# A change to a kernel

A Trainium2 kernel in raw Bass. Each change is traced through the code before it is run; then its result is given, and at the end why.

## The inputs

From the reference program:

~~~python
D_MODEL = 1024
BATCH = 1
SEQ = 256
DEPTH = 2
CTX_LEN = 256
GRID_W = 64
N_MIXERS = 2
N_LAYERS_A = (DEPTH + 1) // 2
N_LAYERS_B = DEPTH // 2
BRANCH_WIDTH = D_MODEL
DA_HEAD_DIM = 64
DA_HEADS = BRANCH_WIDTH // (2 * DA_HEAD_DIM)
DA_QK_WIDTH = DA_HEADS * 2 * DA_HEAD_DIM
DA_IN_WIDTH = 2 * DA_QK_WIDTH + 2 * BRANCH_WIDTH
GQ_HEAD_DIM = 128
GQ_HEADS = BRANCH_WIDTH // GQ_HEAD_DIM
GQ_KV_HEADS = 2
GQ_Q_WIDTH = GQ_HEADS * GQ_HEAD_DIM
GQ_KV_WIDTH = GQ_KV_HEADS * GQ_HEAD_DIM
GQ_IN_WIDTH = GQ_Q_WIDTH + 2 * GQ_KV_WIDTH + BRANCH_WIDTH
ROPE_THETA = 10000.0
Q_BLOCK = 128
NORM_EPS = 1e-6
DEPTH_2 = 1
CHUNK = 64
HEAD_DIM = 64
MIX_WIDTH = D_MODEL
A_WIDTH = MIX_WIDTH // 2
B_WIDTH = MIX_WIDTH - A_WIDTH
A_HEADS = A_WIDTH // HEAD_DIM
B_HEADS = B_WIDTH // HEAD_DIM
KV_LATENT = 128
IDX_HEADS = 4
IDX_DIM = 32
TOPK_MAX = 256
NUM_BUCKETS = 32
MAX_DISTANCE = 128
ROPE_BASE = 10000.0
RMS_EPS = 1e-6
GN_EPS = 1e-5
IN_WIDTH = sum(IN_SIZES)
_drawn_inputs = setup_inputs
def setup_inputs(seed=0):
    out = dict(first_inputs(seed))
    for name, value in second_inputs(seed + 1).items():
        if name != "x":
            out[name + "_2"] = value
    return out
def setup_inputs(seed=0):
    import zlib
    import numpy as np
    out = dict(_drawn_inputs(seed))
    spreads = {}
    factors = {'b_qk_g': 3.729,
     'q_norm_w_2': 8.0,
     'k_norm_w_2': 8.0,
     'kv_norm_w_2': 8.0,
     'rel_bias_2': 14.674,
     'ret_gn_w_2': 103.063,
     'ret_gn_b_2': 93.225,
     'norm2_w_2': 13.773}
    for name, (base, spread) in spreads.items():
        noise = np.random.default_rng([zlib.crc32(name.encode()), seed]).standard_normal(out[name].shape)
        drawn = base * np.exp(spread * noise) if base else spread * noise
        out[name] = __import__('jax').numpy.asarray(drawn.astype(out[name].dtype))
    for name, factor in factors.items():
        out[name] = (out[name] * factor).astype(out[name].dtype)
    return out
~~~

## The kernel

This version passes the check below. Parts that the changes do not touch are left out, as marked.

~~~python
import math
from contextlib import ExitStack
import concourse.bass as bass
from concourse import mybir
F32 = mybir.dt.float32
F32R = mybir.dt.float32r
ALU = mybir.AluOpType
ACTF = mybir.ActivationFunctionType
AX_X = mybir.AxisListType.X
P = 128
D = 1024
KT = D // P
XT = 2
NT = 4
COLS = 512
HALF_KT = 4
RING = 3
HEADS = 8
# ... lines 19 to 26 left out
INADMISSIBLE = -3.0e38
C_SILU, C_PRE, C_N1, C_N2, C_ADAB, C_KV, N_COLS = 0, 16, 32, 40, 48, 96, 97
class Sequence:
    def __init__(self, moved):
        self.moved, self.count, self.last = moved, {}, None
    def note(self, ins, sem):
        self.count[sem.name] = self.count.get(sem.name, 0) + 1
        self.last = (sem, self.count[sem.name])
    def freed(self, ins, name):
        self.last = self.moved(name)
# ... lines 37 to 59 left out
def banks_plan():
    order = {b: [] for b in range(8)}
    place = {}
    def put(name, bank):
        place[name] = (bank, len(order[bank]))
        order[bank].append(name)
# ... lines 66 to 96 left out
    put(("mod1",), 6)
    put(("gate1", 0, 0), 7)
    put(("gate1", 0, 1), 6)
    for c in range(2):
        for s in range(2):
            put(("gate0", s, c), 6 + s)
# ... lines 103 to 106 left out
    for c in range(3):
        for t in gemm_tiles("in1", c):
            put(("turn1", c, t), 2 + t)
    for p in range(XT * HEADS):
        put(("s1", p), 2 + p % 2)
        put(("t1", p), 6)
        put(("pv1", p), 7)
# ... lines 114 to 117 left out
    units("in2", range(6))
    for t in range(XT):
        put(("turn_c", t), 4 + t)
    for t in range(XT):
        for i in range(4):
            put(("idx", t, i), 2 + i)
    for t in range(XT):
        put(("latent", t), 6 + t)
        put(("turn_qa", t), 2 + t)
    put(("bias",), 5)
    for t in range(XT):
# ... lines 129 to 141 stand in the diff
    units("out2", range(2))
    norm("norm3")
    for t in range(XT):
        for c in range(2):
            put(("down", t, c), 2 * t + c)
    for j in range(FFN_STEPS):
        for t in range(XT):
            put(("gu", j, t), 4 + t)
            put(("turn_h", j, t), 6 + t)
    return place
def block_kernel(nc, a, out):
    halves = halves_plan()
    half_no = {key: g for g, key in enumerate(halves)}
    place = banks_plan()
    ctx = ExitStack()
    with ctx:
        def sb(name, shape, dt=F32):
            return ctx.enter_context(nc.sbuf_tensor(name, shape, dt))
        def sem(name):
            return ctx.enter_context(nc.semaphore(name))
        xs = sb("xs", [P, NT, D])
# ... lines 163 to 175 left out
        sc = sb("sc", [P, 8, COLS])
# ... lines 177 to 196 left out
        ss = sb("ss", [P, 256])
# ... lines 198 to 208 left out
        qaT = q_flat[:, 0:1024].rearrange("p (b n) -> p b n", b=4)
        qbT = q_flat[:, 1024:2048].rearrange("p (b n) -> p b n", b=4)
        kbT = q_flat[:, 2048:3072].rearrange("p (b n) -> p b n", b=4)
        kaT = q_flat[:, 3072:3328]
# ... lines 213 to 215 left out
        biasm = kT[:].rearrange("p h n -> p (h n)").rearrange("p (h t k) -> p t h k", h=HEADS, t=XT)
# ... lines 217 to 226 left out
        score = gate0[:, 1, 0:COLS].rearrange("p (t k) -> p t k", t=XT)
        taken = gate0[:, 1, COLS:D].rearrange("p (t k) -> p t k", t=XT)
# ... lines 229 to 237 left out
        psum = ctx.enter_context(nc.psum_tensor("psum", [P, 8, COLS], F32))
        toep_dram = nc.dram_tensor("toep_scratch", (HEADS, COLS), F32, kind="Internal").ap()
        landed = [sem(f"raw_landed{i}") for i in range(RING)]
        s_whi, s_wlo, s_wused = sem("w_hi_ready"), sem("w_lo_ready"), sem("w_first_half_used")
        full = [sem(f"bank{b}_full") for b in range(8)]
        free = [sem(f"bank{b}_free") for b in range(8)]
        s_v, s_a, s_g = sem("vector_seq"), sem("scalar_seq"), sem("pool_seq")
        s_cin, s_xin, s_par, s_par1, s_par2 = sem("consts_in"), sem("x_in"), sem("params_in"), sem("ada1_params_in"), sem("block2_in")
        s_cst = sem("cstat_ready")
        s_mod = sem("mod_rows_ready")
        s_silu = sem("silu_exp")
        s_silu_v = sem("silu_cols")
        s_xn, s_h, s_act = sem("xn_ready"), sem("act_hi_ready"), sem("act_ready")
        s_rot, s_attn = sem("rot_ready"), sem("attn_in_ready")
        s_mx, s_ex, s_comb, s_pt = sem("max_ready"), sem("exp_ready"), sem("probs_ready"), sem("probsT_ready")
        s_tanh, s_sq = sem("tanh_ready"), sem("square_sum_ready")
        s_powin, s_powout = sem("mean_ready"), sem("rstd_ready")
        s_tok = sem("gated_ready")
        s_rinv = sem("rinv_ready")
        s_lamin, s_lamout = sem("lambda_sums"), sem("lambda_exps")
        s_toep, s_toepw, s_toepr, s_idx = sem("toep_ready"), sem("toep_written"), sem("toep_read"), sem("idx_relu_ready")
        s_store = sem("stored")
        s_outr = sem("out_ready")
# ... lines 261 to 266 stand in the diff
        N_CIN = 8
        N_PAR, N_LATE = 3, 10
        mrow1 = act_lo_f32[:, 0:3 * D]
        mrow0g = gate0[:, 0, :]
        k_flat = kT[:].rearrange("p h n -> p (h n)")
        ss_norm = {("norm0", t): t for t in range(NT)}
        ss_norm.update({("norm1", t): 4 + t for t in range(NT)})
        ss_norm.update({("norm2", t): 8 + t for t in range(XT)})
        ss_norm.update({("norm3", t): 10 + t for t in range(XT)})
        ss_post = {("out0", t): 12 + 2 * t for t in range(NT)}
        ss_post.update({("out1", t): 20 + 2 * t for t in range(XT)})
        ss_lat, ss_ka = 24, 26
        def half_src(stage, c, h):
            rows = slice(h * HALF_KT * P, (h + 1) * HALF_KT * P)
            def cut(w, lo, n):
                return w[rows, lo:lo + n].rearrange("(k p) n -> p k n", p=P)
# ... lines 283 to 294 left out
            if stage == "out2":
                return [cut(a["w_out_2"][0], c * COLS, COLS)]
            if stage == "gu":
# ... lines 298 to 317 left out
                key = (stage, c, 1) if stage == "gu" else (stage, c, gemm_tiles(stage, c)[-1])
# ... lines 319 to 352 left out
        def bank(name, n=COLS):
# ... lines 354 to 405 left out
        def bank_full(name):
            return full[place[name][0]]
        def bank_free(name):
            return free[place[name][0]]
        def finished(name):
            b, n = place[name]
            return full[b], n + 1
        def moved(name):
            b, n = place[name]
            return free[b], n + 1
        def tile_cols(t, n=1):
            return slice(t * P, (t + n) * P)
# ... lines 418 to 448 left out
        def _(pe):
            def begin(name):
                b, n = place[name]
                if n:
                    pe.wait_ge(free[b], n)
                return psum[:, b, :]
# ... lines 455 to 466 left out
            def gemm_unit(stage, c, t, parts=(0, 1)):
# ... lines 468 to 471 left out
                for h in parts:
                    pe.wait_ge(s_wlo, g0 + h + 1)
                    hi, lo = w_view(w_hi, g0 + h), w_view(w_lo, g0 + h)
                    for kk in range(HALF_KT):
# ... lines 476 to 480 left out
                        mm = pe.matmul(o[:, 0:n], x_lo, hi[:, kk, :], start=False, stop=(k == KT - 1))
                    if h == 0 and t == (gemm_tiles(stage, c)[-1] if stage != "gu" else XT - 1):
# ... lines 483 to 485 left out
            def ada_half(stage, c, h):
# ... lines 487 to 491 left out
                for kk in range(HALF_KT):
                    k = h * HALF_KT + kk
                    pe.matmul(o, cstat[:, k, :], hi[:, kk, :], start=(k == 0), stop=False)
                    mm = pe.matmul(o, cstat[:, k, :], lo[:, kk, :], start=False, stop=(k == KT - 1))
# ... lines 496 to 499 left out
            def mod_columns(l):
                rows = mrow if l == 0 else mrow1
# ... lines 502 to 504 left out
                for blk in range(2 * KT):
                    mm = pe.matmul(o[:, 2 * blk:2 * blk + 2], rows[:, blk * P:(blk + 1) * P], sel[:, :, 0],
                                   start=True, stop=True)
                mm.then_inc(bank_full((f"mod{l}",)), 1)
            def gate_row(l, s, c):
                rows = mrow1[:, 2 * D:3 * D] if l else mrow0g
# ... lines 511 to 515 left out
            def norm(stage):
                for t in range(norm_tiles[stage]):
                    pe.wait_ge(s_xn, xn_base[stage] + t + 1)
                for k in range(KT):
                    o = begin((stage, k))
                    for t in range(norm_tiles[stage]):
                        mm = pe.transpose(o[:, tile_cols(t)], xn[:, t, k * P:(k + 1) * P], ident[:])
                    mm.then_inc(bank_full((stage, k)), 1)
            def to_feature(stage, tiles, src):
                for t in (range(tiles) if isinstance(tiles, int) else tiles):
                    pe.wait_ge(s_tok, tok_base[stage] + t + 1)
                    for h in range(2):
                        o = begin((stage, t, h))
                        for i in range(HALF_KT):
                            k = h * HALF_KT + i
                            mm = pe.transpose(o[:, tile_cols(i)], src[:, t, k * P:(k + 1) * P], ident[:])
                        mm.then_inc(bank_full((stage, t, h)), 1)
            def turn(name, blocks=4):
                pe.wait_ge(s_rot, rot_no[name] + 1)
                o = begin(name)
                for i in range(blocks):
                    mm = pe.transpose(o[:, tile_cols(i)], rot_buf(name)[:, tile_cols(i)], ident[:])
                mm.then_inc(bank_full(name), 1)
            def turn_probs(name, src, blocks):
                o = begin(name)
                for i in range(blocks):
                    mm = pe.transpose(o[:, tile_cols(i)], src[:, tile_cols(i)], ident[:])
# ... lines 543 to 562 left out
            def scores0(p):
# ... lines 564 to 566 left out
                for s in range(2):
                    rows = slice(64 * s, 64 * s + 64)
                    o = begin(("s0", p, s))
                    pe.matmul(o[:, 0:n], qT[rows, h, tile_cols(t)], kT[rows, h, keys], start=True, stop=True).then_inc(bank_full(("s0", p, s)), 1)
            def values0(p):
# ... lines 572 to 576 left out
                for i in range(blocks):
                    mm = pe.matmul(o[:, 0:P], probs[:, tile_cols(i)], vbuf[:, NT - blocks + i, tile_cols(h)],
# ... lines 579 to 617 left out
            for c, t in units:
                pe.wait_ge(*moved(("turn1", c, t)))
            def scores1(p):
                t, h = divmod(p, HEADS)
                o = begin(("s1", p))
                pe.matmul(o, qT[:, h, tile_cols(t)], kT[:, h // 4, :], start=True, stop=True).then_inc(bank_full(("s1", p)), 1)
            def values1(p):
                t, h = divmod(p, HEADS)
                pe.wait_ge(*moved(("t1", p)))
                o = begin(("pv1", p))
                probs = sc[:, 6 + p % 2, :]
                for i in range(NT):
                    mm = pe.matmul(o[:, 0:P], probs[:, tile_cols(i)], vbuf[:, i, tile_cols(h // 4)],
                                   start=(i == 0), stop=(i == NT - 1))
                mm.then_inc(bank_full(("pv1", p)), 1)
# ... lines 633 to 635 left out
            for p in range(XT * HEADS):
                pe.wait_ge(*moved(("s1", p)))
# ... lines 638 to 653 left out
            for t in range(XT):
                pe.wait_ge(*moved(("in2", 0, t)))
                o = begin(("turn_c", t))
                for i, src in enumerate((lat, iq, ik4)):
                    mm = pe.transpose(o[:, tile_cols(i)], src[:, t, :], ident[:])
                mm.then_inc(bank_full(("turn_c", t)), 1)
            gemm_unit("in2", 1, 1)
            for t in range(XT):
                pe.wait_ge(*moved(("turn_c", t)))
            for t in range(XT):
                for i in range(4):
                    rows = slice(32 * i, 32 * i + 32)
                    o = begin(("idx", t, i))
                    pe.matmul(o[:, 0:256], iqT[rows, tile_cols(t)], ikT[rows, :], start=True, stop=True).then_inc(bank_full(("idx", t, i)), 1)
            pe.wait_ge(s_late, 16 * N_LATE)
            for t in range(XT):
                o = begin(("latent", t))
                pe.matmul(o[:, 0:P], cT[:, tile_cols(t)], w_ukv[:].rearrange("p a d -> p (a d)"),
                              start=True, stop=True).then_inc(bank_full(("latent", t)), 1)
# ... lines 673 to 676 left out
            pe.wait_ge(s_par2, 16 * 4)
            o = begin(("bias",))
            pe.matmul(o[0:HEADS, :], relb[:], onehot, start=True, stop=True).then_inc(bank_full(("bias",)), 1)
# ... lines 680 to 684 left out
            for t in range(XT):
                turn(("turn_kb", t))
                pe.wait_ge(s_ka, t + 1)
                o = begin(("turn_ka", t))
                pe.transpose(o[:, 0:P], ka2[:, t, :], ident[:]).then_inc(bank_full(("turn_ka", t)), 1)
            gemm_unit("in2", 4, 1)
            in2(5)
            for t in range(XT):
                pe.wait_ge(*moved(("turn_qb", t)))
                pe.wait_ge(*moved(("turn_kb", t)))
                pe.wait_ge(*moved(("in2", 4, t)))
            def ret_scores(h):
                rows = slice(64 * (h % 2), 64 * (h % 2) + 64)
                o = begin(("ret_s", h))
# ... lines 699 to 709 stand in the diff
                mm = pe.matmul(y_out[0][:, d], m[:, 0:P], vb[:, 0, d], start=True, stop=True)
                if h == HEADS - 1:
                    mm.then_inc(bank_full(("ret_y", 0)), 1)
                pe.matmul(y_out[1][:, d], m[:, P:256], vb[:, 0, d], start=True, stop=False)
                mm = pe.matmul(y_out[1][:, d], m[:, 256:384], vb[:, 1, d], start=False, stop=True)
                if h == HEADS - 1:
                    mm.then_inc(bank_full(("ret_y", 1)), 1)
                else:
# ... lines 718 to 733 stand in the diff
                for e in range(2):
                    for i in range(2):
                        mm = pe.matmul(o[:, 64 * e:64 * e + 64], probs[:, tile_cols(2 * e + i)], va[:, i, :],
                                       start=(i == 0), stop=(i == 1))
                mm.then_inc(bank_full(("pv2", p)), 1)
            to_feature("turn_o2", XT, mix)
            for c in range(2):
                for t in range(XT):
                    gemm_unit("out2", c, t)
            norm("norm3")
            down_out = {(t, c): begin(("down", t, c)) for t in range(XT) for c in range(2)}
            def turn_hidden(j):
                for t in range(XT):
                    pe.wait_ge(*moved(("gu", j, t)))
                    o = begin(("turn_h", j, t))
                    for i in range(2):
                        mm = pe.transpose(o[:, tile_cols(i)], sc[:, 4 + 2 * (j % 2) + t, tile_cols(i)], ident[:])
                    mm.then_inc(bank_full(("turn_h", j, t)), 1)
            def down(j):
                g = half_no[("down", j, 0)]
                pe.wait_ge(s_wlo, g + 1)
                hi, lo = w_view(w_hi, g), w_view(w_lo, g)
                for t in range(XT):
                    pe.wait_ge(*moved(("turn_h", j, t)))
                    for i in range(2):
                        k = 2 * (j % 2) + i
                        x_hi, x_lo = act_hi[:, k, tile_cols(XT + t)], act_lo[:, k, tile_cols(XT + t)]
                        for c in range(2):
# ... lines 762 to 766 left out
                            mm = pe.matmul(o, x_lo, hi[:, i, w], start=False, stop=last)
                            if last:
                                mm.then_inc(bank_full(("down", t, c)), 1)
                if not last:
                    mm.then_inc(s_wused, 1)
# ... lines 772 to 781 left out
        def _(act):
            seq = Sequence(moved)
            done_halves = [0]
            def split_through(g):
                while done_halves[0] <= min(g, len(halves) - 1):
                    n = done_halves[0]
                    act.wait_ge(landed[n % RING], landed_at[n])
                    if n >= RING:
                        act.wait_ge(*released[n - RING])
                    seq.note(act.activation(w_hi[:, n % RING, 0:half_size(n)], raw[:, n % RING, 0:half_size(n)],
                                             ACTF.Copy).then_inc(s_whi, 1), s_whi)
                    done_halves[0] += 1
            def run_chunk(stage, c, unit, before_norm=False):
                g0 = half_no[(stage, c, 0)]
                tiles = gemm_tiles(stage, c)
                for t in tiles:
                    if t == tiles[-1] and not before_norm:
                        split_through(g0 + 3)
                    unit(c, t)
                if not before_norm:
                    split_through(g0 + 4)
            def square_sum(name, src, dst_junk, accum=None):
                act.wait_ge(*seq.last)
                if accum is None:
                    ins = act.activation(dst_junk, src, ACTF.Square)
                else:
                    ins = act.activation(dst_junk, src, ACTF.Square, accum_out=accum)
                assert seq.count.get(s_sq.name, 0) == sq_no[name], name
                seq.note(ins.then_inc(s_sq, 1), s_sq)
            def norm_modulated(stage, l):
                for k in range(KT + 2):
# ... lines 813 to 821 left out
                    if k >= 2:
                        act.wait_ge(*moved((stage, k - 2)))
# ... lines 824 to 983 left out
            def exp1(p):
# ... lines 985 to 988 left out
                seq.freed(act.activation(sc[:, p % 2, :], psum[:, b, :], ACTF.Exp, bias=nmax[:, p % 2, 0:1],
                                             accum_out=rsum[:, p % 2, 0:1]).then_inc(bank_free(("s1", p)), 1), ("s1", p))
# ... lines 991 to 1014 left out
            def unit2(c, t):
                name = ("in2", c, t)
                ps = psum[:, place[name][0], :]
                if c == 0:
                    act.wait_ge(*finished(name))
                    seq.note(act.activation(iq[:, t, :], ps[:, 128:256], ACTF.Copy).then_inc(s_a, 1), s_a)
                    seq.note(act.activation(ik4[:, t, :].rearrange("p (r d) -> p r d", r=4),
                                             ps[:, 256:288].unsqueeze(1).broadcast_to((P, 4, 32)), ACTF.Copy).then_inc(s_a, 1), s_a)
                    seq.note(act.activation(iw[:, t, :], ps[:, 288:292], ACTF.Copy, scale=0.5).then_inc(s_a, 1), s_a)
                    square_sum(("lat", t), ps[:, 0:P], vecs[:], ss[:, ss_lat + t:ss_lat + t + 1])
                elif c == 1:
                    act.wait_ge(*finished(name))
                    square_sum(("qa", t), ps, sc[:, 5 + t, :])
                    if t == 0:
                        for u in range(XT):
# ... lines 1030 to 1032 left out
                            seq.note(act.activation(cT[:, tile_cols(u)], tp[:, 0:P], ACTF.Copy,
                                                     scale=cols[:, C_KV:C_KV + 1]).then_inc(s_a, 1), s_a)
                            seq.note(act.activation(iqT[:, tile_cols(u)], tp[:, P:2 * P], ACTF.Copy).then_inc(s_a, 1), s_a)
                            seq.freed(act.activation(ikT[:, tile_cols(u)], tp[:, 2 * P:3 * P], ACTF.Copy).then_inc(bank_free(nm), 1), nm)
                    else:
                        for u in range(XT):
                            for i in range(4):
                                nm = ("idx", u, i)
                                act.wait_ge(*finished(nm))
                                seq.freed(act.activation(relus[:, u, i, :], psum[:, place[nm][0], 0:256], ACTF.Relu,
                                                         scale=32.0 ** -0.5).then_inc(bank_free(nm), 1), nm)
                elif c == 2:
                    nm = ("latent", t)
                    act.wait_ge(*finished(nm))
                    square_sum(("ka", t), psum[:, place[nm][0], 0:64], vecs[:, 0:64], ss[:, ss_ka + t:ss_ka + t + 1])
                    if t == 1:
                        for u in range(XT):
                            move(qaT[:, :, tile_cols(u)], ("turn_qa", u), scale=0.125)
                elif c == 3:
                    if t == 1:
                        for u in range(XT):
                            move(qbT[:, :, tile_cols(u)], ("turn_qb", u))
                elif c == 4:
                    move(vb[:, t, :], name)
                    if t == 0:
                        for u in range(XT):
                            move(kbT[:, :, tile_cols(u)], ("turn_kb", u), scale=0.125)
                            move(kaT[:, tile_cols(u)], ("turn_ka", u), n=P)
                else:
# ... lines 1062 to 1070 stand in the diff
                    v = sc[:, p % 2, 256 * e:256 * e + 256]
# ... lines 1072 to 1087 stand in the diff
                if j:
                    act.wait_ge(*moved(("gu", j - 1, t)))
                seq.note(act.activation(sc[:, t, 0:256], psum[:, 4 + t, 0:256], ACTF.Tanh, scale=0.5).then_inc(s_tanh, 1), s_tanh)
            def hidden_hi(j):
                for t in range(XT):
                    act.wait_ge(*finished(("turn_h", j, t)))
                    if j >= 2:
                        act.wait_ge(*released[half_no[("down", j - 2, 0)]])
                    ps = psum[:, 6 + t, 0:256].rearrange("p (k n) -> p k n", k=2)
                    k = 2 * (j % 2)
                    seq.note(act.activation(act_hi[:, k:k + 2, tile_cols(XT + t)], ps, ACTF.Copy).then_inc(s_h, 1), s_h)
            for j in range(FFN_STEPS):
# ... lines 1100 to 1102 left out
                split_through(half_no.get(("gu", j + 1, 0), 0))
                gate_tanh(j, 1)
                split_through(half_no.get(("gu", j + 1, 1), 0))
                split_through(half_no[("down", j, 0)])
            hidden_hi(FFN_STEPS - 1)
        @block.gpsimd
        def _(pool):
            seq = Sequence(moved)
# ... lines 1111 to 1117 left out
            def powers_through(key):
                while n_pows[0] <= pow_at[key][0]:
                    n, w = pows[n_pows[0]]
                    pool.wait_ge(s_powin, n_pows[0] + 1)
                    seq.note(pool.tensor_tensor(rstd[:, n:n + w], ms[:, n:n + w], half_neg[:, 0:w], ALU.pow).then_inc(s_powout, 1), s_powout)
                    n_pows[0] += 1
            powers_through(("norm0", NT - 1))
# ... lines 1125 to 1135 left out
            for t in range(NT):
                pool.wait_ge(*moved(("in0", 6, t)))
                pool.wait_ge(*moved(("in0", 7, t)))
                z = zbuf[:, t, :].rearrange("p (h d) -> p h d", d=P)
                seq.note(pool.tensor_tensor(z, z, subln[:].unsqueeze(1).broadcast_to((P, HEADS, P)), ALU.mult).then_inc(s_zg, 1), s_zg)
            for t in range(NT):
                powers_through(("sub", t))
                n = pow_at[("sub", t)][1]
                o = qT[:, :, tile_cols(t)]
                pool.wait_ge(*seq.last)
                seq.note(pool.tensor_tensor(o, o, rstd[:, n:n + HEADS].unsqueeze(2).broadcast_to((P, HEADS, P)), ALU.mult).then_inc(s_og, 1), s_og)
                if t < NT - 1:
# ... lines 1148 to 1153 stand in the diff
            seq = Sequence(moved)
            done_halves = [0]
            def split_through(g):
                while done_halves[0] <= min(g, len(halves) - 1):
                    n = done_halves[0]
                    r = slice(0, half_size(n))
                    dve.wait_ge(s_whi, n + 1)
                    seq.note(dve.tensor_tensor(w_lo[:, n % RING, r], raw[:, n % RING, r],
                                                w_hi[:, n % RING, r].bitcast(F32), ALU.subtract).then_inc(s_wlo, 1), s_wlo)
                    done_halves[0] += 1
            def run_chunk(stage, c, unit, before_norm=False):
                g0 = half_no[(stage, c, 0)]
                tiles = gemm_tiles(stage, c)
                for t in tiles:
                    if t == tiles[-1] and not before_norm:
                        split_through(g0 + 3)
                    unit(c, t)
                if not before_norm:
                    split_through(g0 + 4)
            def free_bank(name):
                dve.wait_ge(*seq.last)
                seq.freed(dve.tensor_copy(ss[0:1, 255:256], psum[0:1, place[name][0], 0:1]).then_inc(bank_free(name), 1), name)
            def mean_power(key, sums, width, scale, eps=EPS):
                i, n, w = pow_at[key]
                assert i == seq.count.get(s_powin.name, 0) and w == width, key
                seq.note(dve.tensor_scalar(ms[:, n:n + w], sums, scale, eps, ALU.mult, ALU.add).then_inc(s_powin, 1), s_powin)
# ... lines 1180 to 1185 left out
            def norm_in(stage):
                tiles = norm_tiles[stage]
                for t in range(tiles):
                    squares((stage, t))
                    n0 = ss_norm[(stage, t)]
                    mean_power((stage, t), ss[:, n0:n0 + 1], 1, 1.0 / D)
                for t in range(tiles):
                    assert seq.count.get(s_xn.name, 0) == xn_base[stage] + t
                    seq.note(dve.tensor_scalar(xn[:, t, :], xs[:, t, :], rs((stage, t)), None, ALU.mult).then_inc(s_xn, 1), s_xn)
            def norm_lo_modulated(stage, l):
                for k in range(KT + 2):
                    if k < KT:
                        dve.wait_ge(s_modx, act_base[stage] + k + 1)
                        r = slice(XT * P, NT * P)
                        seq.freed(dve.tensor_scalar(sc[:, 4 + k % 4, r], psum[:, place[(stage, k)][0], r], mod[:, l, 0, k, 1:2],
                                                    mod[:, l, 1, k, 1:2], ALU.mult, ALU.add).then_inc(bank_free((stage, k)), 1), (stage, k))
# ... lines 1202 to 1205 left out
            def norm_lo(stage):
                c0, r = NORM_COLS[stage], slice(0, XT * P)
                for k in range(KT):
                    dve.wait_ge(s_h, h_base[stage] + k + 1)
                    seq.freed(dve.scalar_tensor_tensor(out=act_lo[:, k, r], in0=psum[:, place[(stage, k)][0], r],
                                                       scalar=cols[:, c0 + k:c0 + k + 1], in1=act_hi[:, k, r].bitcast(F32),
                                                       op0=ALU.mult, op1=ALU.subtract).then_inc(bank_free((stage, k)), 1), (stage, k))
            def to_feature(stage, tiles):
                dve.wait_ge(*finished(last_unit(before_act[stage])))
                for t in (range(tiles) if isinstance(tiles, int) else tiles):
                    for h in range(2):
# ... lines 1217 to 1220 left out
                        seq.freed(dve.tensor_tensor(act_lo[:, r, tile_cols(t)], ps,
                                                        act_hi[:, r, tile_cols(t)].bitcast(F32), ALU.subtract).then_inc(bank_free(name), 1), name)
            def rope(src, table, heads, half, dst, src_name=None, on_done=None):
# ... lines 1224 to 1232 left out
                ins = dve.tensor_tensor(tb[:, :, 1, :], x[:, :, 0, :], one_sin, ALU.mult)
                if src_name:
                    seq.freed(ins.then_inc(bank_free(src_name), 1), src_name)
# ... lines 1236 to 1239 left out
                seq.note(dve.tensor_tensor(o[:, :, 1, :], ta[:, :, 1, :], tb[:, :, 1, :], ALU.add).then_inc(s_rot, 1), s_rot)
# ... lines 1241 to 1246 left out
            seq.note(dve.scalar_tensor_tensor(out=silu_t[:, 1, :], in0=silu_t[:, 1, :], scalar=1.0,
                                               in1=silu_t[:, 0, :], op0=ALU.add, op1=ALU.mult).then_inc(s_v, 1), s_v)
# ... lines 1249 to 1251 left out
            seq.freed(dve.tensor_copy(cols[:, 0:N_COLS], psum[:, place[("cols",)][0], 0:N_COLS]).then_inc(bank_free(("cols",)), 1), ("cols",))
# ... lines 1253 to 1268 left out
            def mod_sums(l):
# ... lines 1270 to 1273 left out
                for w in range(2):
                    ins = dve.tensor_tensor(mod[:, l, 1 - w], ps[:, w], b[:, w].unsqueeze(2).broadcast_to((P, KT, 2)), ALU.add)
# ... lines 1276 to 1401 left out
            def norm_mean(stage, t):
                squares((stage, t))
                n0 = ss_norm[(stage, t)]
                mean_power((stage, t), ss[:, n0:n0 + 1], 1, 1.0 / D)
            def normed(stage, t):
                seq.note(dve.tensor_scalar(xn[:, t, :], xs[:, t, :], rs((stage, t)), None, ALU.mult).then_inc(s_xn, 1), s_xn)
# ... lines 1408 to 1431 left out
            def unit1(c, t):
# ... lines 1433 to 1444 left out
                r, buf = rs(key), sc[:, 7, :] if t < XT else rot_buf(nm)
                for h in range(w):
                    ins = dve.scalar_tensor_tensor(out=buf[:, tile_cols(h)], in0=psum[:, place[name][0], tile_cols(h)],
# ... lines 1448 to 1490 left out
            for t in range(XT):
                z = zbuf[:, t, :].rearrange("p (h d) -> p h d", d=P)
                seq.note(dve.scalar_tensor_tensor(out=z, in0=qT[:, :, tile_cols(t)], scalar=0.5, in1=z,
                                                   op0=ALU.mult, op1=ALU.mult).then_inc(s_tok, 1), s_tok)
# ... lines 1495 to 1503 left out
            def unit2(c, t):
                name = ("in2", c, t)
                ps = psum[:, place[name][0], :]
                if c == 0:
                    squares(("lat", t))
                    mean_power(("lat", t), ss[:, ss_lat + t:ss_lat + t + 1], 1, 1.0 / P)
                    seq.freed(dve.tensor_scalar(lat[:, t, :], ps[:, 0:P], rs(("lat", t)), None, ALU.mult).then_inc(bank_free(name), 1), name)
                elif c == 1:
                    squares(("qa", t))
                    n0 = 120 + 8 * t
                    seq.note(dve.tensor_reduce(ss[:, n0:n0 + 8], sc[:, 5 + t, :].rearrange("p (h d) -> p h d", d=64),
                                                AX_X, ALU.add).then_inc(s_v, 1), s_v)
                    dve.wait_ge(*seq.last)
                    mean_power(("qa", t), ss[:, n0:n0 + 8], 8, 1.0 / 64)
                    buf = sc[:, 7, :].rearrange("p (h d) -> p h d", d=64)
                    v = ps.rearrange("p (h d) -> p h d", d=64)
                    dve.wait_ge(*seq.last)
                    seq.freed(dve.tensor_tensor(buf, v, rs(("qa", t)).unsqueeze(2).broadcast_to((P, 8, 64)), ALU.mult).then_inc(bank_free(name), 1), name)
# ... lines 1522 to 1524 left out
                    seq.note(dve.tensor_tensor(rot_buf(nm).rearrange("p (h d) -> p h d", d=64), buf,
                                                qkn2[:, 0, :].unsqueeze(1).broadcast_to((P, 8, 64)), ALU.mult).then_inc(s_rot, 1), s_rot)
# ... lines 1527 to 1558 left out
            def keys2(t):
                squares(("ka", t))
                nm = ("latent", t)
                lp = psum[:, place[nm][0], :]
                mean_power(("ka", t), ss[:, ss_ka + t:ss_ka + t + 1], 1, 1.0 / 64)
                dve.wait_ge(*finished(("turn_c", XT - 1)))
                seq.note(dve.tensor_copy(va[:, t, :], lp[:, 64:128]).then_inc(s_v, 1), s_v)
                r = rs(("ka", t))
# ... lines 1567 to 1571 left out
            def index_scores(t):
                acc = score[:, t, :]
                for i in range(4):
                    dve.wait_ge(*moved(("idx", t, i)))
                    r = relus[:, t, i, :]
                    if i:
                        dve.wait_ge(*seq.last)
                        seq.note(dve.scalar_tensor_tensor(out=acc, in0=r, scalar=iw[:, t, i:i + 1], in1=acc,
                                                           op0=ALU.mult, op1=ALU.add).then_inc(s_v, 1), s_v)
                    else:
                        seq.note(dve.tensor_scalar(acc, r, iw[:, t, 0:1], None, ALU.mult).then_inc(s_v, 1), s_v)
                dve.wait_ge(*seq.last)
                for half in range(2):
                    limit = t * P + 64 * (half + 1)
                    if limit < 256:
                        seq.note(dve.memset(score[64 * half:64 * half + 64, t, limit:256], INADMISSIBLE).then_inc(s_v, 1), s_v)
            def top(t, first, last):
                acc = score[:, t, :]
                for _ in range(first, last):
                    dve.wait_ge(*seq.last)
                    seq.note(dve.max(best, acc).then_inc(s_v, 1), s_v)
                    dve.wait_ge(*seq.last)
# ... lines 1594 to 1605 stand in the diff
                    dve.wait_ge(s_yret, h - 1)
                ps = psum[:, place[nm][0], :]
# ... lines 1608 to 1614 stand in the diff
                yc = sc[:, 4 + t, :].rearrange("p (h d) -> p h d", d=64)
                n0 = 140 + 16 * t
                seq.note(dve.tensor_reduce(ss[:, n0:n0 + 8], y, AX_X, ALU.add).then_inc(s_v, 1), s_v)
                dve.wait_ge(*seq.last)
                seq.note(dve.tensor_scalar(ss[:, n0:n0 + 8], ss[:, n0:n0 + 8], 1.0 / 64, None, ALU.mult).then_inc(s_v, 1), s_v)
# ... lines 1620 to 1641 stand in the diff
                t, hp = divmod(p, 4)
                dve.wait_ge(s_ex, p + 1)
                seq.note(dve.reciprocal(rinv[:, p % 2, 0:2], rsum[:, p % 2, :]).then_inc(s_v, 1), s_v)
                dve.wait_ge(*seq.last)
                dve.wait_ge(*finished(("pv2", p)))
# ... lines 1647 to 1653 stand in the diff
                    seq.freed(ins.then_inc(bank_free(("pv2", p)), 1), ("pv2", p))
            def group_mean(t):
                squares(("gn", t))
                n0 = 140 + 16 * t + 8
                seq.note(dve.tensor_reduce(ss[:, n0:n0 + 8], sc[:, 6 + t, :].rearrange("p (h d) -> p h d", d=64), AX_X, ALU.add).then_inc(s_v, 1), s_v)
                dve.wait_ge(*seq.last)
                mean_power(("gn", t), ss[:, n0:n0 + 8], 8, 1.0 / 64, GN_EPS)
            def group_norm(t):
                yc = sc[:, 4 + t, :].rearrange("p (h d) -> p h d", d=64)
                flat = sc[:, 4 + t, :]
                seq.note(dve.tensor_tensor(yc, yc, rs(("gn", t)).unsqueeze(2).broadcast_to((P, 8, 64)), ALU.mult).then_inc(s_v, 1), s_v)
                dve.wait_ge(*seq.last)
                seq.note(dve.tensor_tensor(flat, flat, gn_wb[:, 0, :], ALU.mult).then_inc(s_v, 1), s_v)
# ... lines 1667 to 1693 stand in the diff
                n_tanh[0] += 1
                th, hid = sc[:, t, 0:256], sc[:, 4 + 2 * (j % 2) + t, 0:256]
                seq.note(dve.scalar_tensor_tensor(out=sc[:, 2 + t, 0:256], in0=th, scalar=1.0, in1=psum[:, 4 + t, 0:256],
                                                   op0=ALU.add, op1=ALU.mult).then_inc(s_v, 1), s_v)
                dve.wait_ge(*seq.last)
                if j >= 2:
                    dve.wait_ge(*finished(("turn_h", j - 2, t)))
                seq.freed(dve.scalar_tensor_tensor(out=hid, in0=sc[:, 2 + t, 0:256], scalar=0.5,
                                                       in1=psum[:, 4 + t, 256:512], op0=ALU.mult, op1=ALU.mult).then_inc(bank_free(nm), 1), nm)
            def hidden_lo(j):
                for t in range(XT):
# ... lines 1705 to 1707 left out
                    hi = act_hi[:, k:k + 2, tile_cols(XT + t)].bitcast(F32)
                    seq.freed(dve.tensor_tensor(act_lo[:, k:k + 2, tile_cols(XT + t)], ps, hi, ALU.subtract).then_inc(bank_free(("turn_h", j, t)), 1), ("turn_h", j, t))
            for j in range(FFN_STEPS):
# ... lines 1711 to 1713 left out
                split_through(half_no.get(("gu", j + 1, 0), 0))
                gate_up(j, 1)
                split_through(half_no.get(("gu", j + 1, 1), 0))
                split_through(half_no[("down", j, 0)])
            hidden_lo(FFN_STEPS - 1)
            for t in range(XT):
                for c in range(2):
                    nm = ("down", t, c)
                    dve.wait_ge(*finished(nm))
                    v = xs[:, t, c * COLS:(c + 1) * COLS]
                    seq.note(dve.tensor_tensor(v, v, psum[:, place[nm][0], :], ALU.add).then_inc(s_outr, 1), s_outr)
def _constants():
# ... lines 1726 to 1734 left out
    rows, cols = tok // 64, tok % 64
# ... lines 1736 to 1760 left out
def kernel(**inputs):
# ... lines 1762 to 1770 left out
    for key, v in arrays.items():
        args[key[3:]] = nc.dram_tensor(key, v.shape, mybir.dt.from_np(v.dtype), kind="ExternalInput").ap()
# ... lines 1773 to 1776 left out
~~~

## The check

Each version is built for the chip and then run in the instruction-level simulator with its race detector on. The run must end, and the outputs must be finite and agree with the reference within bounds. A version can fail by a data race, a semaphore race, a deadlock, NaN or inf, wrong values, a read of memory that it has not written, or a refusal by the build. The simulator fills memory that was never written with NaN and refuses most reads of bytes that still belong to an earlier tile. The race detector takes semaphore waits and drains, with what follows from them, as order. Queue order serves between TensorE's matmuls and transposes, except in the row-tile case below; on another engine it does not order a compute instruction's write after an earlier compute instruction's read, whatever the distance. It also counts as data races, when nothing orders them, two engines on one PSUM bank and 32-partition quadrant, reads included; two matmuls from different row tiles of one tiling mode into one bank and quadrant; and two Pool instructions in which different Q7 cores both read or both write the same 16 partitions, the cores being counted from each operand's start partition. A wait on an engine's compute instruction covers its earlier compute instructions. Most reads of SBUF or PSUM bytes last written under another tensor's name are refused, padding included.

## Change 1, to the kernel above

~~~diff
--- before.py
+++ after.py
@@ -129,13 +129,12 @@
         put(("turn_ka", t), 6 + t)
         put(("turn_qb", t), 2 + t)
         put(("turn_kb", t), 4 + t)
+    for t in range(XT):
+        put(("ret_y", t), t)
     for h in range(HEADS):
-        put(("ret_s", h), 2 + h % 2)
-    for t in range(XT):
-        put(("ret_y", t), 6 + t)
+        put(("ret_s", h), 4 + h % 2)
     for p in range(8):
-        put(("s2", p, 0), 2 + 2 * (p % 2))
-        put(("s2", p, 1), 3 + 2 * (p % 2))
+        put(("s2", p), 2 + p % 2)
         put(("t2", p), 6)
         put(("pv2", p), 7)
     to_feature("turn_o2", XT)
@@ -261,6 +260,7 @@
         s_yc = sem("centred")
         s_half = sem("minus_half")
         s_modx, s_psq = sem("x_modulated"), sem("product_square_sum_ready")
+        s_mark, s_masked = sem("taken_ready"), sem("bias_masked")
         s_late, s_sub, s_ka = sem("late_params_in"), sem("subln_scaled"), sem("keys_normed")
         s_zg, s_og = sem("gate_branch_weighted"), sem("head_outputs_normed")
         s_res, s_yret = sem("residual_ready"), sem("retention_head_done")
@@ -699,11 +699,7 @@
                 pe.matmul(o[:, 0:256], kbT[rows, h // 2, 0:P], qbT[rows, h // 2, 0:256], start=True, stop=True)
                 pe.matmul(o[:, 256:384], kbT[rows, h // 2, P:256], qbT[rows, h // 2, P:256],
                               start=True, stop=True).then_inc(bank_full(("ret_s", h)), 1)
-            y_out = [begin(("ret_y", t)) for t in range(XT)]
-            ret_scores(0)
-            for h in range(HEADS):
-                if h + 1 < HEADS:
-                    ret_scores(h + 1)
+            def ret_values(h):
                 pe.wait_ge(*moved(("ret_s", h)))
                 m = sc[:, 4 + h % 2, :]
                 d = slice(64 * h, 64 * h + 64)
@@ -718,16 +714,25 @@
                     mm.then_inc(s_yret, 1)
             def scores2(p):
                 t, hp = divmod(p, 4)
+                o = begin(("s2", p))
                 for e in range(2):
                     rows = slice(64 * e, 64 * e + 64)
-                    o = begin(("s2", p, e))
-                    pe.matmul(o[:, 0:256], qaT[rows, hp, tile_cols(t)], kaT[rows, :], start=True, stop=True).then_inc(bank_full(("s2", p, e)), 1)
+                    mm = pe.matmul(o[:, 256 * e:256 * e + 256], qaT[rows, hp, tile_cols(t)], kaT[rows, :], start=True, stop=True)
+                mm.then_inc(bank_full(("s2", p)), 1)
+            y_out = [begin(("ret_y", t)) for t in range(XT)]
             scores2(0)
+            ret_scores(0)
+            ret_scores(1)
             for p in range(8):
                 if p + 1 < 8:
                     scores2(p + 1)
                 pe.wait_ge(s_ex, p + 1)
                 turn_probs(("t2", p), sc[:, p % 2, :], 4)
+                for h in (2 * p, 2 * p + 1):
+                    if h < HEADS:
+                        ret_values(h)
+                    if h + 2 < HEADS:
+                        ret_scores(h + 2)
                 pe.wait_ge(*moved(("t2", p)))
                 o = begin(("pv2", p))
                 probs = sc[:, 2 + p % 2, :]
@@ -1062,9 +1067,6 @@
                     tanh_half(gb[:, t, :], name)
             for c in range(6):
                 run_chunk("in2", c, unit2)
-            for t in range(XT):
-                act.wait_ge(s_yc, t + 1)
-                square_sum(("gn", t), sc[:, 4 + t, :], sc[:, 6 + t, :])
             for p in range(8):
                 act.wait_ge(s_mx, (NT + XT) * HEADS + p + 1)
                 for e in range(2):
@@ -1072,16 +1074,24 @@
                     seq.note(act.activation(v, v, ACTF.Exp, bias=nmax[:, p % 2, e:e + 1],
                                              accum_out=rsum[:, p % 2, e:e + 1]).then_inc(s_ex if e else s_a, 1), s_ex if e else s_a)
                 move(sc[:, 2 + p % 2, :], ("t2", p), wait_for=("pv2", p - 2) if p >= 2 else None)
+                if p == 4:
+                    for t in range(XT):
+                        act.wait_ge(s_yc, t + 1)
+                        square_sum(("gn", t), sc[:, 4 + t, :], sc[:, 6 + t, :])
             to_feature("turn_o2", XT)
-            for c in range(2):
-                run_chunk("out2", c, lambda c, t: None)
-            for t in range(XT):
-                act.wait_ge(*moved(("out2", 0, t)))
-                act.wait_ge(*moved(("out2", 1, t)))
-                square_sum(("norm3", t), xs[:, t, :],
-                           sc[:, 2 * (t % 2):2 * (t % 2) + 2, :].rearrange("p a n -> p (a n)"),
-                           ss[:, ss_norm[("norm3", t)]:ss_norm[("norm3", t)] + 1])
+            def unit_out2(c, t):
+                if c == 1:
+                    act.wait_ge(*moved(("out2", 0, t)))
+                    act.wait_ge(*moved(("out2", 1, t)))
+                    square_sum(("norm3", t), xs[:, t, :],
+                               sc[:, 2 * (t % 2):2 * (t % 2) + 2, :].rearrange("p a n -> p (a n)"),
+                               ss[:, ss_norm[("norm3", t)]:ss_norm[("norm3", t)] + 1])
+            run_chunk("out2", 0, unit_out2)
+            unit_out2(1, 0)
+            split_through(half_no[("gu", 0, 1)])
+            unit_out2(1, 1)
             norm("norm3")
+            split_through(half_no[("gu", 0, 1)] + 1)
             n_tanh = [0]
             def gate_tanh(j, t):
                 act.wait_ge(*finished(("gu", j, t)))
@@ -1148,6 +1158,12 @@
                     z = zbuf[:, t, :].rearrange("p (h d) -> p h d", d=P)
                     pool.wait_ge(*seq.last)
                     seq.note(pool.tensor_tensor(z, o, z, ALU.mult).then_inc(s_tok, 1), s_tok)
+            powers_through(("ka", XT - 1))
+            pool.wait_ge(s_toepr, 32)
+            for t in range(XT):
+                pool.wait_ge(s_mark, t + 1)
+                seq.note(pool.tensor_tensor(biasm[:, t], biasm[:, t], taken[:, t, :].unsqueeze(1).broadcast_to((P, HEADS, 256)),
+                                            ALU.add).then_inc(s_masked, 1), s_masked)
             powers_through(("norm3", XT - 1))
         @block.vector
         def _(dve):
@@ -1594,12 +1610,11 @@
                     seq.note(dve.match_replace(acc, best, acc, LOWEST).then_inc(s_v, 1), s_v)
             def mark(t):
                 dve.wait_ge(*seq.last)
-                seq.note(dve.tensor_scalar(taken[:, t, :], score[:, t, :], -3.2e38, INADMISSIBLE,
-                                            ALU.is_gt, ALU.mult).then_inc(s_v, 1), s_v)
+                seq.note(dve.tensor_scalar(taken[:, t, :], score[:, t, ::-1], -3.2e38, INADMISSIBLE,
+                                            ALU.is_gt, ALU.mult).then_inc(s_mark, 1), s_mark)
             for c in range(6):
                 run_chunk("in2", c, unit2)
-            dve.wait_ge(s_par2, 16 * 4)
-            for h in range(HEADS):
+            def decayed(h):
                 nm = ("ret_s", h)
                 dve.wait_ge(*finished(nm))
                 if h >= 2:
@@ -1608,7 +1623,7 @@
                 m = sc[:, 4 + h % 2, :]
                 seq.note(dve.tensor_tensor(m[:, 0:256], ps[:, 0:256], decay[:, h, :], ALU.mult).then_inc(s_v, 1), s_v)
                 seq.freed(dve.tensor_tensor(m[:, 256:384], ps[:, 256:384], decay[:, h, 0:P], ALU.mult).then_inc(bank_free(nm), 1), nm)
-            for t in range(XT):
+            def centred(t):
                 nm = ("ret_y", t)
                 dve.wait_ge(*finished(("ret_y", 1)))
                 y = psum[:, place[nm][0], :].rearrange("p (h d) -> p h d", d=64)
@@ -1620,22 +1635,19 @@
                 dve.wait_ge(*seq.last)
                 seq.note(dve.tensor_tensor(yc, y, ss[:, n0:n0 + 8].unsqueeze(2).broadcast_to((P, 8, 64)), ALU.subtract).then_inc(s_yc, 1), s_yc)
                 free_bank(nm)
-            dve.wait_ge(s_toepr, 32)
+            dve.wait_ge(s_par2, 16 * 4)
             def max2(p):
                 t, hp = divmod(p, 4)
                 buf = sc[:, p % 2, :]
                 if p >= 2:
                     dve.wait_ge(*finished(("t2", p - 2)))
-                for e in range(2):
-                    nm = ("s2", p, e)
-                    dve.wait_ge(*finished(nm))
-                    rev = biasm[:, t, 2 * hp + e, ::-1]
-                    seq.freed(dve.tensor_tensor(buf[:, 256 * e:256 * e + 256], psum[:, place[nm][0], 0:256], rev,
-                                                    ALU.add).then_inc(bank_free(nm), 1), nm)
-                dve.wait_ge(*seq.last)
+                nm = ("s2", p)
+                dve.wait_ge(*finished(nm))
+                if hp == 0:
+                    dve.wait_ge(s_masked, t + 1)
                 v = buf.rearrange("p (e k) -> p e k", e=2)
-                seq.note(dve.tensor_tensor(v, v, taken[:, t, :].unsqueeze(1).broadcast_to((P, 2, 256)),
-                                            ALU.add).then_inc(s_v, 1), s_v)
+                seq.freed(dve.tensor_tensor(v, psum[:, place[nm][0], :].rearrange("p (e k) -> p e k", e=2),
+                                            biasm[:, t, 2 * hp:2 * hp + 2, ::-1], ALU.add).then_inc(bank_free(nm), 1), nm)
                 dve.wait_ge(*seq.last)
                 seq.note(dve.tensor_reduce(nmax[:, p % 2, :], v, AX_X, ALU.max, negate=True).then_inc(s_mx, 1), s_mx)
             def out2(p):
@@ -1647,7 +1659,7 @@
                 ps = psum[:, 7, 0:P].rearrange("p (e d) -> p e d", e=2)
                 dst = mix[:, t, hp * P:(hp + 1) * P].rearrange("p (e d) -> p e d", e=2)
                 ins = dve.tensor_tensor(dst, ps, rinv[:, p % 2, 0:2].unsqueeze(2).broadcast_to((P, 2, 64)), ALU.mult)
-                if hp == 3:
+                if p == 7:
                     seq.note(ins.then_inc(s_tok, 1), s_tok)
                     free_bank(("pv2", p))
                 else:
@@ -1667,27 +1679,41 @@
                 dve.wait_ge(*seq.last)
                 seq.note(dve.tensor_tensor(flat, flat, gn_wb[:, 1, :], ALU.add).then_inc(s_v, 1), s_v)
                 dve.wait_ge(*seq.last)
+                done = s_v if t else s_tok
                 seq.note(dve.scalar_tensor_tensor(out=mix[:, t, 512:1024], in0=flat, scalar=0.5, in1=gb[:, t, :],
-                                                   op0=ALU.mult, op1=ALU.mult).then_inc(s_v, 1), s_v)
+                                                   op0=ALU.mult, op1=ALU.mult).then_inc(done, 1), done)
             max2(0)
             for p in range(8):
                 if p + 1 < 8:
                     max2(p + 1)
-                if p < XT:
-                    group_mean(p)
-                elif p < 2 * XT:
-                    group_norm(p - XT)
+                for h in (2 * p, 2 * p + 1):
+                    if h < HEADS:
+                        decayed(h)
+                if p == 5:
+                    group_mean(0)
+                    group_mean(1)
+                elif p > 5:
+                    group_norm(p - 6)
                 out2(p)
+                if p == 3:
+                    centred(0)
+                    centred(1)
             to_feature("turn_o2", XT)
             def add_out(c, t):
                 nm = ("out2", c, t)
                 dve.wait_ge(*finished(nm))
                 v = xs[:, t, c * COLS:(c + 1) * COLS]
                 seq.freed(dve.tensor_tensor(v, v, psum[:, place[nm][0], :], ALU.add).then_inc(bank_free(nm), 1), nm)
-            for c in range(2):
-                run_chunk("out2", c, add_out)
-            norm_in("norm3")
+            run_chunk("out2", 0, add_out)
+            add_out(1, 0)
+            norm_mean("norm3", 0)
+            add_out(1, 1)
+            normed("norm3", 0)
+            norm_mean("norm3", 1)
+            normed("norm3", 1)
+            split_through(half_no[("gu", 0, 1)])
             norm_lo("norm3")
+            split_through(half_no[("gu", 0, 1)] + 1)
             def gate_up(j, t):
                 nm = ("gu", j, t)
                 dve.wait_ge(s_tanh, n_tanh[0] + 1)
~~~

### Trace

Step 1. The diff in order:
- Bank plan: `ret_y` moves to banks 0 and 1, `ret_s` to 4 and 5, and `s2` becomes one name per p in bank 2 + p % 2.
- Semaphores: `s_mark` and `s_masked` are new.
- PE: `ret_values(h)` becomes a function. `scores2` puts both e halves in one bank. Retention is interleaved with the p loop.
- Scalar: the `gn` square sums move to after p == 4. The `norm3` sums and weight splits are reordered.
- Pool: adds `taken` into `biasm`.
- Vector: `mark` writes reversed and increments `s_mark`. `decayed` and `centred` become functions. `max2` is one add over both halves. `s_tok` increments move. The `norm3` work is reordered.

Step 2. Bank plan against issue order. Bank 2 ends with `turn_qb` 0, then s2 0, 2, 4, 6. Bank 4 has `turn_kb` 0, then ret_s 0, 2, 4, 6. PE issues them in that order: `scores2(0)`, `ret_scores(0)`, `ret_scores(1)`, then `ret_scores(h + 2)` after `ret_values(h)`. `begin` waits `free[b] >= n`, so each tenant follows the release of the previous one. The bank rules of `units` and `to_feature` are left out, so the rest of banks 0 and 1 cannot be counted.

Step 3. New `scores2(p)`. The lines are `o = begin(("s2", p))`, then for e = 0, 1 `rows = slice(64 * e, 64 * e + 64)` and `pe.matmul(o[:, 256 * e:256 * e + 256], qaT[rows, hp, tile_cols(t)], kaT[rows, :], start=True, stop=True)`.
For p = 0: e = 0 contracts over partitions 0-63 and writes bank 2, columns 0-255, partitions 0-127. e = 1 contracts over partitions 64-127 and writes bank 2, columns 256-511, partitions 0-127. Both have K = 64 and an output on partitions 0-127, so they are row tiles at 0 and 64 of the same tiling mode.
Question: does queue order on TensorE cover the pair? The Trainium skill's PSUM page says that two TensorE writes from different row tiles of one tiling mode into one bank and quadrant collide, disjoint columns being no help, because bank and quadrant are the unit. Its TensorE page has matmuls on different row groups running concurrently, starting a few nanoseconds apart.
No wait stands between e = 0 and e = 1: `begin` is called once, before the loop, and only the second matmul increments anything. The removed code called `begin(("s2", p, e))` with banks 2 + 2 * (p % 2) and 3 + 2 * (p % 2), so the two row tiles never shared a bank. The new pair is unordered in all four quadrants of bank 2, and recurs for every p (bank 3 for p = 1).

Step 4. Is another pair like it present? `ret_scores(h)` uses one row half for both of its matmuls, and h and h + 1 go to banks 4 and 5. h = 0 and h = 2 share bank 4 and rows 0-63. `idx` uses rows 32i in banks 2 + i. `scores0` keeps a bank name per s. Only `scores2` mixes row tiles in one bank.
The two `start=True` flags in s2 would not corrupt each other's values by themselves: the second clears bits, not data, and neither half accumulates further.

Step 5. Mask algebra. `taken[k]` = f(`score[255-k]`), Pool adds it to `biasm[k]`, and `max2` reads `::-1`, giving bias[255-k] + f(score[k]). That agrees with the old sum. `taken` is written with `s_mark` incremented, and Pool waits `s_mark >= t + 1`. Pool waits `s_toepr >= 32` before touching `biasm`. `max2` waits `s_masked >= 1` at p = 0 and `>= 2` at p = 4. Pool's operands are all SBUF. The calls to `mark` are in left-out lines.

Step 6. Deadlock over the interleave.
- p = 0: Vector runs `max2(0)`, `max2(1)`, `decayed(0)`, `decayed(1)`. PE issues s2 0, ret_s 0, ret_s 1, s2 1, waits `s_ex >= 1`, turns probabilities, then runs `ret_values(0)`, `ret_scores(2)`, `ret_values(1)`, `ret_scores(3)`. Each is fed by something earlier.
- p = 1: `decayed(2)` waits `s_yret >= 1`, given by `ret_values(0)`; `decayed(3)` waits 2.
- p = 3: `ret_values(7)` fills both `ret_y`. Vector's `centred` follows `out2(3)` and waits `finished(("ret_y", 1))`.
- p = 4: Scalar waits `s_yc` 1 and 2 after its `t2` 4 copy, which Vector's earlier `centred` supplies. `group_mean` at p = 5 then gets its squares.
No cycle appears.

Step 7. The `sc` slots. `m` is in 4 and 5, and `centred` writes 4 and 5 only after the final `ret_y` matmul, which covers all reads of `m`. Squares go to 6 and 7, s2 to 0 and 1, transposed probabilities to 2 and 3. No overlap is met.

Step 8. `s_tok`. `group_norm(0)` at p = 6 gives +1, after `out2(3)` on the same engine, so `mix[:, 0]` is whole. `out2(7)` gives +1 after `group_norm(1)`, so `mix[:, 1]` is whole. The total stays 2. The `p == 7` branch also keeps its `free_bank`.

Step 9. `norm3` and the splits. The old second chunk split through `("gu", 0, 1)` before the last tile and one more after it. Scalar does the first of these between the two `norm3` square sums, still before the last tile, and the second after `norm`. Vector does both later, once `xn` is written. Nothing in `norm` waits for those halves. The mean order is still t = 0, then 1, and the square sums wait for `moved` of both c.

Step 10. Weighing. The one fault found is in step 3. It is met at the first `scores2(0)`, before any result of the new mask or retention order is used, and it holds on every schedule, since nothing in the code separates the two matmuls. The other hunks close on printed lines, apart from the omitted ones noted. The race detector should report two row tiles in one PSUM bank and quadrant.

Verdict before the run: it fails with a data race (chance of passing: 4 in 100).

### Result

The version failed with a data race.

~~~text
PsumBankConflict: PSUM bank conflict (core 0): PE WRITE(psum) and the earlier PE WRITE(psum) both use PSUM bank 2, partitions 0-31, and nothing orders them: the earlier instruction is PE instruction #2523 and engine PE is only synchronized with PE instructions through #2522. PSUM collision: two Tensor Engine matmuls from different row tiles (stationary operands at SBUF partitions 0 and 64, tiling mode 64x128) write the same PSUM bank quadrant (partitions 0-127 and 0-127) without ordering. The PE array runs different row tiles of one tiling mode concurrently; on trn2 this is NRT error 1004 (PSUM_COLLISION) at 4 or more fp32 columns per matmul and silently wrong sums at 1-2 columns.
Prior Instruction I-3579 :  PE Matmult wait:S[bank2_free]>=45 out=[dt.float32@psum_set+1024:[[4096, 128], [1, 256]]] in=[dt.float32@qT_set+3072:[[4096, 64], [1, 256]], dt.float32@qT_set:[[4096, 64], [1, 128]]] start_tensor_calc=True stop_tensor_calc=True tile_size=(64, 128) tile_position=(0, 0) 
Current Instruction I-3580 :  PE Matmult out=[dt.float32@psum_set+1280:[[4096, 128], [1, 256]]] in=[dt.float32@qT_set+265216:[[4096, 64], [1, 256]], dt.float32@qT_set+262144:[[4096, 64], [1, 128]]] start_tensor_calc=True stop_tensor_calc=True tile_size=(64, 128) tile_position=(64, 0)  update:S[bank2_full]++1
~~~

## Trying a fix

Step 3 found this fault. I-3579 is the e = 0 matmul of `scores2(0)` at tile_position (0, 0), and I-3580 the e = 1 one at (64, 0). PE instruction #2523 is the first, while PE is synchronized only through #2522. A repair must place a completion wait between them.

~~~diff
--- before.py
+++ after.py
@@ -262,4 +262,5 @@
         s_modx, s_psq = sem("x_modulated"), sem("product_square_sum_ready")
         s_mark, s_masked = sem("taken_ready"), sem("bias_masked")
+        s_half_score = sem("first_half_score_done")
         s_late, s_sub, s_ka = sem("late_params_in"), sem("subln_scaled"), sem("keys_normed")
         s_zg, s_og = sem("gate_branch_weighted"), sem("head_outputs_normed")
@@ -719,4 +720,7 @@
                     rows = slice(64 * e, 64 * e + 64)
                     mm = pe.matmul(o[:, 256 * e:256 * e + 256], qaT[rows, hp, tile_cols(t)], kaT[rows, :], start=True, stop=True)
+                    if e == 0:
+                        mm.then_inc(s_half_score, 1)
+                        pe.wait_ge(s_half_score, p + 1)
                 mm.then_inc(bank_full(("s2", p)), 1)
             y_out = [begin(("ret_y", t)) for t in range(XT)]
~~~

The e = 0 matmul of each p raises the new semaphore to p + 1 on completion, and PE waits for that count before the e = 1 matmul. The increment depends on nothing later, so the wait adds no cycle, and each increment follows the previous wait. The bank counts, the shared bank and the single vector add stay. What remains is a second fault behind the first, most likely in left-out bank rules, `mark` calls or weight halves. Chance of passing: 85 in 100.

The patched version passed the check.

The run confirms that the wait on `s_half_score` orders the two matmuls of each `scores2(p)` and that the rest of the change passes in the simulator; it was not run on a chip. The patch cures the fault and keeps the shared bank, its alternation over p and the single add in `max2`. It gives up the overlap of the two row tiles within one p. The try said that a repair must place a completion wait between them, which is too strict: a separate bank for each e, as before the change, would also remove the fault. No other printed place needs the same mending.

## Why change 1 failed

Queue order on TensorE does not cover different row tiles of one tiling mode that write one bank and quadrant, and disjoint columns do not help, since the unit is bank and quadrant. The stated check and the Trainium skill's PSUM page give this rule. Before the change a separate bank for each e protected these lines, with no wait needed. The page measured error 1004 at 4 or more fp32 columns, and each of these matmuls has 256, so a chip would be harmed too (not run).

The trace in hindsight. Step 3 decided it. Recounting finds one slip: step 2 says that bank 2 ends with the s2 tenants, but `put(("down", t, c), 2 * t + c)` later gives it `("down", 1, 0)`. The order that step 2 checks is not changed by this.

Step 4's remark on `scores0` rests on left-out bank lines, and step 9's remarks on Scalar's `norm`, whose body is left out (PE's is printed), and on the order of the weight halves, since `halves_plan` is left out. Step 5 leaves the calls to `mark` unseen, and step 2 leaves banks 0 and 1 uncounted. The failing run stopped at the first `scores2` pair. The patched version keeps the Pool masking, the interleave and the `norm3` order, which supports steps 5 to 9 in the simulator only. It also keeps both halves in one bank with both `start=True` flags, which agrees with step 4's remark on their values.

To carry over. When a change merges per-half outputs into one PSUM bank, compare the start partitions of the matmul operands: halves at 0 and 64 are different row tiles, and where they are of one tiling mode and their outputs share a 32-partition quadrant they need separate banks, or a wait or an explicit drain between them, even with disjoint columns.
